# Two-layer network with SSM, Fourier, attention branches and gated feed-forward layers

A Trainium2 kernel in Tile, and a series of changes to it. Each change is traced through the code, then its result is given.

The kernel keeps the residual rows in `self.h` and, per sublayer, writes a normalised, modulated and transposed copy as the F32R pair `uhi`/`ulo`. The weights that feed `mm3` pass through `chunk`, which splits each into `hi` and `lo`, and `mm3` adds three matmul products in PSUM to recover precision. In `mixer`, the generator `main` issues projections while `interleave` steps side generators for the SSM, `fnet` and one `attention` stream per head pair. Tiles share slots by tag, such as two `kr` slots in SBUF and three `a` slots in PSUM. Recorded reads and writes of each tile give the waits between engines, and slots of a tag are handed out in the order of first writes in the code.

## The inputs

The reference program's inputs, by name, type and shape:

~~~text
x: float32 [1, 256, 1024]
c: float32 [1, 1024]
ctx: float32 [1, 256, 1024]
c_ctx: float32 [1024]
w_mod: float32 [2, 1024, 9216]
b_mod: float32 [2, 9216]
ln_g: float32 [2, 3, 1024]
ln_b: float32 [2, 3, 1024]
ffn_w_gate: float32 [2, 2, 1024, 2816]
ffn_w_up: float32 [2, 2, 1024, 2816]
ffn_w_down: float32 [2, 2, 2816, 1024]
w_in: float32 [2, 1024, 5120]
ssm_log_dt: float32 [2, 2, 16]
ssm_a_re: float32 [2, 2, 16, 64]
ssm_a_im: float32 [2, 2, 16, 64]
ssm_b_re: float32 [2, 2, 16, 64, 16]
ssm_b_im: float32 [2, 2, 16, 64, 16]
ssm_c_re: float32 [2, 2, 16, 16, 64]
ssm_c_im: float32 [2, 2, 16, 16, 64]
ssm_d: float32 [2, 256]
ssm_w_glu: float32 [2, 256, 256]
ssm_b_glu: float32 [2, 256]
na_rpb: float32 [2, 8, 15, 31]
w_br_ssm: float32 [2, 256, 1024]
w_br_fnet: float32 [2, 256, 1024]
w_br_na: float32 [2, 512, 1024]
w_out: float32 [2, 1024, 1024]
~~~

## The kernel

This version passes the check below. Parts that the changes do not touch are left out, as marked.

~~~python
from contextlib import ExitStack
import numpy as np
import concourse.bass as bass
import concourse.tile as tile
from concourse import mybir
from concourse.masks import make_identity
F32 = mybir.dt.float32
F32R = mybir.dt.float32r
I32 = mybir.dt.int32
AF = mybir.ActivationFunctionType
OP = mybir.AluOpType
D = 1024
DFF = 2816
NFF = DFF // 128
DEPTH = 2
KT = 8
LN_EPS = 1e-6
ALPHA = (2 * DEPTH) ** 0.25
TT_S = {0: 0, 1: 0, 2: 1, 3: 1}
MIXER = True
Z_PR, Z_PI, Z_T, Z_F, Z_RHO, ZN = 0, 36, 72, 200, 208, 212
class Kernel:
    def __init__(self, tc, ctx, I, out):
        self.tc, self.nc, self.I, self.out = tc, tc.nc, I, out
        E = ctx.enter_context
        P = lambda **k: E(tc.tile_pool(**k))
        self.const = P(name="const", bufs=1)
        self.wraw = P(name="wraw", bufs=3)
        self.whl = P(name="whl", bufs=4)
        self.sm = P(name="sm", bufs=6)
        self.dram = P(name="dram", bufs=1, space=bass.MemoryType.DRAM)
    def pool(self, es, name):
        return es.enter_context(self.tc.tile_pool(name=name, bufs=1, reuse_waits="tile"))
    def psum(self, es, **n):
        for k, b in n.items():
            setattr(self, "ps" + k, es.enter_context(self.tc.tile_pool(
                name="ps" + k, bufs=b, space=bass.MemoryType.PSUM, reuse_waits="tile")))
    def chunk(self, ap, n=2048):
        nc = self.nc
        res = []
        for o in range(0, n, 1024):
            m = min(1024, n - o)
            raw = self.wraw.tile([128, 1024], F32, name="raw", tag="raw")
            nc.sync.dma_start(raw[:, :m], ap[:, o:o + m])
            hi = self.whl.tile([128, 1024], F32R, name="whi", tag="whi")
            lo = self.whl.tile([128, 1024], F32R, name="wlo", tag="wlo")
            nc.scalar.copy(hi[:, :m], raw[:, :m])
            self.nlo += 1
            e = nc.gpsimd if self.pool_lo and self.nlo % self.pool_lo == 0 else nc.vector
            e.tensor_sub(lo[:, :m], raw[:, :m], hi[:, :m].bitcast(F32))
            res.append((hi, lo))
        return res
    def mm3(self, ps, a, b, start, stop):
        mm = self.nc.tensor.matmul
        mm(ps, a[0], b[0], start=start, stop=False)
        mm(ps, a[0], b[1], start=False, stop=False)
        mm(ps, a[1], b[0], start=False, stop=stop)
    def setup(self):
        nc, I, C = self.nc, self.I, self.const
        self.h = C.tile([128, 4, D], F32, name="h")
        nc.scalar.dma_start(self.h[:, 0:2], I["hx"][:, 0:2])
        nc.scalar.dma_start(self.h[:, 2:4], I["hx"][:, 2:4])
        self.ident = C.tile([128, 128], F32, name="ident")
        make_identity(nc, self.ident)
        self.gates = {}
        self.sel = C.tile([128, 2], F32, name="sel")
        nc.sync.dma_start(self.sel, I["sel"])
        cr = self.const.tile([128, KT, 32], F32, name="cr")
        nc.sync.dma_start(cr, I["cT"])
        self.cT = C.tile([128, KT, 32], F32, name="cTs")
        nc.scalar.activation(self.cT, cr, AF.Silu)
        self.bmT = C.tile([128, DEPTH, 72], F32, name="bmT")
        nc.sync.dma_start(self.bmT, I["b_modT"])
        self.modT = C.tile([128, 48, 2], F32, name="modT", bufs=2)
        self.modT = {0: self.modT}
        self.uhi = C.tile([128, KT, 512], F32R, name="uhi")
        self.ulo = C.tile([128, KT, 512], F32R, name="ulo")
        self.gdram = {}
        self.bst = {}
        self.lag, self.gw = (6, 2, 1), {}
        self.nlo, self.pool_lo = 0, 0
    def mod_chunk(self, l, n):
        nc, I = self.nc, self.I
        if l not in self.modT:
            self.modT[l] = self.const.tile([128, 48, 2], F32, name="modT", tag="modT", bufs=2)
        ps = self.psd.tile([128, 512], F32, name="pm", tag="d")
        for r in range(2):
            for hf in range(2):
                w = self.wmp.tile([128, 2, 512], F32, name="wm", tag="wm", bufs=2)
                nc.sync.dma_start(w, I["w_mod"][l, n, r, :, 2 * hf:2 * hf + 2])
                for j in range(2):
                    q = 2 * hf + j
                    nc.tensor.matmul(ps[32 * q:32 * q + 32], self.cT[:, 4 * r + q], w[:, j],
                                     start=r == 0, stop=r == 1, tile_position=(0, 32 * q))
        sb = self.sm.tile([128, 512], F32, name="msb", tag="msb", bufs=1)
        nc.scalar.copy(sb, ps)
        i, half = divmod(n, 2)
        if i % 3 != 2:
            pt = self.psd.tile([128, 4, 128], F32, name="pmt", tag="d")
            for j in range(4):
                nc.tensor.transpose(pt[:, j], sb[:, 128 * j:128 * j + 128], self.ident)
            red = self.sm.tile([128, 4, 2], F32, name="mred", tag="mred", bufs=2)
            nc.vector.tensor_reduce(red, pt.rearrange("p j (q r) -> p j r q", q=4)[:, :, 0:2, :],
                                    axis=mybir.AxisListType.X, op=OP.add)
            slot = 8 * (i - i // 3) + 4 * half
            b = self.bmT[:, l, 4 * n:4 * n + 4, None].to_broadcast([128, 4, 2])
            nc.vector.scalar_tensor_tensor(self.modT[l][:, slot:slot + 4], red, 1.0 if i % 3 == 1 else 0.0, b,
                                           op0=OP.add, op1=OP.add)
        else:
            p2 = self.psd.tile([128, 512], F32, name="pm2", tag="d")
            nc.tensor.matmul(p2[:2], self.sel, sb, start=True, stop=True)
            br = self.sm.tile([2, 512], F32, name="br", tag="br", bufs=1)
            nc.sync.dma_start(br, I["b_mod"][l:l + 1, 512 * n:512 * n + 512].to_broadcast([2, 512]))
            row = self.sm.tile([2, 512], F32, name="grow", tag="grow", bufs=1)
            nc.vector.tensor_add(row, p2[:2], br)
            if i != 5:
                nc.vector.tensor_scalar_mul(row, row, 0.5)
            if (l, i) not in self.gdram:
                self.gdram[l, i] = self.dram.tile([2, D], F32, name=f"gd{l}{i}")
            nc.sync.dma_start(self.gdram[l, i][:, 512 * half:512 * half + 512], row)
    def bn(self, tt, ch):
        if ch == 0 or tt not in self.bst:
            self.bst[tt] = self.sm.tile([128, 2, 6], F32, name="bst", tag="bst")
        self.nc.vector.bn_stats(self.bst[tt][:, ch], self.h[:, tt, 512 * ch:512 * ch + 512])
    def rsqrt(self, var, scale):
        nc = self.nc
        v = self.sm.tile([128, 4], F32, name="nv", tag="nv")
        y, yi = v[:, 2:3], v[:, 2:3].bitcast(I32)
        nc.vector.tensor_scalar(v[:, 0:1], var, scale, LN_EPS, op0=OP.mult, op1=OP.add)
        nc.vector.tensor_scalar(yi, v[:, 0:1].bitcast(I32), 1, None, op0=OP.arith_shift_right)
        nc.vector.tensor_scalar(yi, yi, -1.0, float(0x5F3759DF), op0=OP.mult, op1=OP.add)
        nc.vector.tensor_scalar(v[:, 1:2], v[:, 0:1], -0.5, None, op0=OP.mult)
        for _ in range(3):
            nc.vector.scalar_tensor_tensor(v[:, 3:4], y, v[:, 1:2], y, op0=OP.mult, op1=OP.mult)
            nc.vector.scalar_tensor_tensor(y, v[:, 3:4], 1.5, y, op0=OP.add, op1=OP.mult)
        return y
    def row_stats(self, tt):
        mv = self.sm.tile([128, 2], F32, name="mv", tag="mv")
        self.nc.vector.bn_aggr(mv, self.bst.pop(tt))
        return mv[:, 0:1], self.rsqrt(mv[:, 1:2], 1.0)
    def modulate(self, pool, l, slot, tt, nmu, rs):
        nc = self.nc
        xn = pool.tile([128, D], F32, name="xn", tag="xn", bufs=2)
        nb = self.sm.tile([128, 1], F32, name="nb", tag="nb")
        nc.vector.tensor_mul(nb, nmu, rs)
        nc.scalar.activation(xn, self.h[:, tt], AF.Identity, bias=nb, scale=rs)
        s = TT_S[tt]
        cs = slice(128 * tt, 128 * tt + 128)
        for g in range(2):
            pt = self.psd.tile([128, 4, 128], F32, name="put", tag="d")
            for j in range(4):
                nc.tensor.transpose(pt[:, j], xn[:, 128 * (4 * g + j):128 * (4 * g + j) + 128], self.ident)
            v = pool.tile([128, 4, 128], F32, name="uv", tag="uv", bufs=2)
            for j in range(4):
                k = 4 * g + j
                sh = self.modT[l][:, 8 * slot + k, s:s + 1]
                sc = self.modT[l][:, 8 * slot + 8 + k, s:s + 1]
                nc.scalar.activation(v[:, j], pt[:, j], AF.Identity, bias=sh, scale=sc)
            ks = slice(4 * g, 4 * g + 4)
            nc.vector.tensor_copy(self.uhi[:, ks, cs], v)
            nc.gpsimd.tensor_sub(self.ulo[:, ks, cs], v, self.uhi[:, ks, cs].bitcast(F32))
    def load_norm(self, pool, l, i, gate, streams):
        nc, I = self.nc, self.I
        r = {}
        for s in streams:
            t = pool.tile([128, D], F32, name=f"gbc{s}", tag=f"gbc{s}", bufs=1)
            nc.sync.dma_start(t, self.gdram[l, gate][s:s + 1, :].to_broadcast([128, D]))
            r[s] = t
        r["g"] = pool.tile([128, D], F32, name="lng", tag="lng", bufs=1)
        nc.sync.dma_start(r["g"], I["ln_g"][l, i:i + 1].to_broadcast([128, D]))
        r["b"] = pool.tile([128, D], F32, name="lnb", tag="lnb", bufs=1)
        nc.sync.dma_start(r["b"], I["ln_b"][l, i:i + 1].to_broadcast([128, D]))
        return r
    def evac(self, pool, nrm, tt, ch, ps, first, final):
        nc = self.nc
        cs = slice(512 * ch, 512 * ch + 512)
        t = pool.tile([128, 512], F32, name="ev", tag="ev", bufs=2)
        nc.vector.tensor_mul(t, ps, nrm[TT_S[tt]][:, cs])
        hh = self.h[:, tt, cs]
        if first:
            nc.vector.scalar_tensor_tensor(hh, hh, ALPHA, t, op0=OP.mult, op1=OP.add)
        else:
            nc.vector.tensor_add(hh, hh, t)
        if final:
            self.bn(tt, ch)
    def boundary(self, pool, nrm, tt, nxt):
# ... lines 187 to 189 left out
        xn = pool.tile([128, D], F32, name="xn1", tag="xn", bufs=2)
        q = sm.tile([128, 3], F32, name="q", tag="q")
# ... lines 192 to 199 left out
    def ffn(self, l, f, tiles, nxt, mid, fill):
        tc, nc, I = self.tc, self.nc, self.I
        T = 128 * len(tiles)
# ... lines 203 to 205 left out
        with ExitStack() as es:
# ... lines 207 to 209 left out
            for fh in range(2):
# ... lines 211 to 220 left out
                for ch in range(2):
                    ps = {t: self.psd.tile([128, 512], F32, name="pd", tag="d") for t in tiles}
# ... lines 223 to 225 left out
                    def step(k, t):
                        i = tiles.index(t)
                        hi, lo = ws[k]
                        self.mm3(ps[t], (gt[k][:, 0, 128 * i:128 * i + 128], gt[k][:, 1, 128 * i:128 * i + 128]),
                                 (hi, lo), start=k == 0, stop=k == 10)
# ... lines 231 to 252 left out
    def gate_up(self, pool, l, f, ff, n, T):
        nc = self.nc
        gt, W, PS = [], [], []
        for i in range(n):
            W.append(self.chunk(self.I["w_gu"][l, f, ff + i]))
            PS.append([self.psg.tile([128, 512], F32, name="p" + x, tag="g") for x in "gu"])
        parts = [(0, T)] if n == 1 else [(0, T // 2), (T // 2, T)]
        for a, b in parts:
# ... lines 261 to 263 left out
            for c in range(n):
                for kh in range(2):
                    hi, lo = W[c][kh]
                    for j in range(4):
                        k = 4 * kh + j
                        u = (self.uhi[:, k, a:b], self.ulo[:, k, a:b])
                        for i in range(2):
                            o = 512 * i + 128 * j
# ... lines 272 to 274 left out
        for pg, pu in PS:
            sg = pool.tile([128, 512], F32, name="sg", tag="sg", bufs=2)
            nc.scalar.activation(sg[:, :T], pg[:, :T], AF.Silu)
            g32 = pool.tile([128, 512], F32, name="g32", tag="g32", bufs=2)
            nc.vector.tensor_mul(g32[:, :T], sg[:, :T], pu[:, :T])
            gg = pool.tile([128, 2, 512], F32R, name="gT", tag="gT", bufs=11)
            nc.scalar.copy(gg[:, 0, :T], g32[:, :T])
            nc.vector.tensor_sub(gg[:, 1, :T], g32[:, :T], gg[:, 0, :T].bitcast(F32))
            gt.append(gg)
        return gt
    def exp_acc(self, W, out, x):
        V = self.nc.vector
        MAGIC = 12582912.0
# ... lines 288 to 306 left out
    def sincos(self, W, sn, cs, x):
        V = self.nc.vector
        MAGIC = 12582912.0
# ... lines 310 to 322 left out
        for i in range(1, 15):
            fact.append(fact[-1] * i)
        a, b = W("ta"), W("tb")
        V.tensor_scalar(a, q, 1 / fact[13], None, op0=OP.mult)
# ... lines 327 to 336 left out
        V.tensor_mul(a, a, a)
        V.tensor_scalar(cs, a, -2.0, 1.0, op0=OP.mult, op1=OP.add)
    def zoh(self):
        nc, I = self.nc, self.I
        V = nc.vector
        self.zd = self.dram.tile([DEPTH, 8, 128, ZN], F32, name="zd")
        with ExitStack() as es:
            pool = self.pool(es, "zoh")
            n = 32 * DEPTH
            def W(name, dt=F32, shape=(n,)):
                return pool.tile([128, *shape], dt, name=name, tag=name, bufs=1)
            prm = pool.tile([128, 3, n], F32, name="prm")
            nc.sync.dma_start(prm, I["ssm_a"])
            sgn = pool.tile([128, 1], F32, name="sgn")
# ... lines 351 to 365 left out
            def cmul(outr, outi, ar, ai, br, bi, k):
                x = tmp[:, :k]
                b0 = lambda z: z[:, None, :].to_broadcast([128, k, n])
                V.tensor_mul(x, ai, b0(bi))
                V.tensor_mul(outr, ar, b0(br))
                V.tensor_sub(outr, outr, x)
                V.tensor_mul(x, ai, b0(br))
                V.tensor_mul(outi, ar, b0(bi))
                V.tensor_add(outi, outi, x)
# ... lines 375 to 397 left out
            T = {}
# ... lines 399 to 402 left out
            def square():
                V.tensor_mul(t, ec, ec)
                V.tensor_mul(u, e_s, e_s)
                V.scalar_tensor_tensor(e_s, e_s, 2.0, ec, op0=OP.mult, op1=OP.mult)
                V.tensor_sub(ec, t, u)
                V.tensor_mul(t, ec, ec)
                V.tensor_mul(u, e_s, e_s)
                V.tensor_add(t, t, u)
                V.tensor_scalar(t, t, -0.5, 1.5, op0=OP.mult, op1=OP.add)
                V.tensor_mul(ec, ec, t)
                V.tensor_mul(e_s, e_s, t)
            for k in range(1, 9):
                square()
                if k >= 3:
                    c_, s_ = T["t2" if k < 6 else "t1"]
                    m = 1 << ((k - 3) % 3)
                    cmul(c_[:, m:2 * m], s_[:, m:2 * m], c_[:, :m], s_[:, :m], ec, e_s, m)
            pk = W("pk", shape=(DEPTH, 8, ZN))
            for src, off, signed in ((pr, Z_PR, 0), (pi, Z_PI, 1)):
                if signed:
                    V.tensor_scalar(src, src, sgn, None, op0=OP.mult)
                sv = src.rearrange("p j (l w e) -> p j l w e", l=DEPTH, w=8)
                for l in range(DEPTH):
                    for e in range(4):
                        s_ = sv[:, :, l, :, e].rearrange("p j w -> p w j")
                        V.tensor_copy(pk[:, l, :, off + 9 * e:off + 9 * e + 9], s_ if e < 2 else s_[:, :, ::-1])
            V.tensor_scalar(f[:, 1], f[:, 1], sgn, None, op0=OP.mult)
            for l in range(DEPTH):
                ls = slice(32 * l, 32 * l + 32)
                by_unit = lambda z: z[:, ls].rearrange("p (w e) -> p w e", w=8)
                for i, (nm, j) in enumerate((("t1", 0), ("t1", 1), ("t2", 0), ("t2", 1))):
# ... lines 434 to 436 left out
                    for a_ in range(8):
                        V.tensor_copy(pk[:, l, :, Z_T + 32 * i + a_:Z_T + 32 * i + 32:8], by_unit(src[:, a_]))
                V.tensor_copy(pk[:, l, :, Z_F:Z_F + 4], by_unit(f[:, 0]))
                V.tensor_copy(pk[:, l, :, Z_F + 4:Z_F + 8], by_unit(f[:, 1]))
                V.tensor_copy(pk[:, l, :, Z_RHO:Z_RHO + 4], by_unit(rho))
                nc.sync.dma_start(self.zd[l].rearrange("u p z -> p u z"), pk[:, l])
    def ssm_start(self, l, pool):
        nc, I = self.nc, self.I
        self.nsg = pool.tile([128, 1], F32, name="nsg")
        nc.sync.dma_start(self.nsg, I["nsgn"])
        self.msk = pool.tile([128, 64], F32, name="msk")
        nc.gpsimd.memset(self.msk, 1.0)
        nc.gpsimd.memset(self.msk[:, 0:1], 0.0)
        self.dd = pool.tile([16, 16, 16], F32, name="dd")
        dr = pool.tile([16, 16, 16], F32, name="dr", tag="x1", bufs=1)
        nc.sync.dma_start(dr.rearrange("p g c -> p (g c)"), I["ssm_d"][l:l + 1].to_broadcast([16, 256]))
        nc.gpsimd.tensor_mul(self.dd, dr, self.ident[:16, None, :16].to_broadcast([16, 16, 16]))
    def ssm_prep(self, l, pool, u):
        nc, I = self.nc, self.I
        G = nc.gpsimd
        T = lambda nm, shape, bufs=1: pool.tile(shape, F32, name=nm, tag=nm, bufs=bufs)
        prm = T("sprm", [128, 4, 4, 16], 2)
        nc.sync.dma_start(prm, I["ssm_bc"][l, u])
        Z = T("zk", [128, ZN], 2)
# ... lines 461 to 495 left out
        H = T("H", [128, 4, 64], 2)
# ... lines 497 to 499 left out
    def ssm_s1(self, l, pool, u, q):
        nc = self.nc
        T = lambda nm, shape, bufs=1: pool.tile(shape, F32, name=nm, tag=nm, bufs=bufs)
        pt = self.pss.tile([128, 4, 128], F32, name="pst", tag="s")
# ... lines 504 to 506 left out
        wb = q["wb"] = T("wb", [128, 4, 128])
        nc.scalar.copy(wb, pt)
        pk = self.pss.tile([16, 4, 8, 16], F32, name="psk", tag="s")
        for c in range(4):
            nc.tensor.matmul(pk[:, c], q["bb"][:, 0, c], q["ca"][:, c, c // 2:c // 2 + 8], start=True, stop=True)
        kk = T("kk", [16, 2, 15, 16])
        nc.scalar.copy(kk[:, :, 0:8], pk[:, 2:4])
        nc.scalar.copy(kk[:, :, 8:15], pk[:, 0:2, 1:8])
        nc.vector.tensor_add(kk[:, :, 7], kk[:, :, 7], pk[:, 0:2, 0])
        nc.vector.tensor_add(kk[:, :, 7], kk[:, :, 7], self.dd[:, 2 * u:2 * u + 2])
        kd = self.dram.tile([16, 2, 240], F32, name=f"kd{l}{u}")
# ... lines 518 to 522 left out
    def ssm_s2(self, pool, u, q, Zs):
        nc = self.nc
        V = nc.vector
        T = lambda nm, shape, bufs=1: pool.tile(shape, F32, name=nm, tag=nm, bufs=bufs)
        pu = self.pss.tile([128, 2, 64], F32, name="psu", tag="s")
        for g in range(2):
            nc.tensor.transpose(pu[:, g], Zs[:, 2 * (u % 4) + g].rearrange("n s c -> n (s c)"), self.ident[:64, :64])
        U = q["U"] = T("U", [128, 2, 64], 2)
        nc.scalar.copy(U, pu)
        yield 1
        pv = self.pss.tile([128, 4, 64], F32, name="psv", tag="s")
        for c in range(4):
# ... lines 535 to 549 left out
        H = q["H"]
# ... lines 551 to 553 left out
    def ssm_s3(self, u, q, yh, NR):
        nc = self.nc
        U, H, ca, mt = q["U"], q["H"], q["ca"], q["mt"]
        py = self.pss.tile([64, 2, 128], F32, name="psy", tag="s")
        for g in range(2):
            mm = nc.tensor.matmul
            mm(py[:NR, g], U[:, g, :NR], mt[:, g], start=True, stop=False)
            mm(py[:NR, g], H[:, g, :NR], ca[:, g, 1:9], start=False, stop=False)
            mm(py[:NR, g], H[:, 2 + g, :NR], ca[:, 2 + g, 0:8], start=False, stop=True)
        for g in range(2):
            ch = 32 * (u % 4) + 16 * g
            nc.scalar.copy(yh[:NR, :, ch:ch + 16], py[:NR, g].rearrange("n (t c) -> n t c", t=8))
    def ssm_stream(self, l, pool, zt, yS, T):
        NR = T // 8
# ... lines 568 to 570 left out
        def load(hf):
            zr = pool.tile([64, 8, 128], F32, name="zr", tag="ga", bufs=1)
            nc.sync.dma_start(zr, zv[:, :, 128 * hf:128 * hf + 128])
            Zs[hf] = pool.tile([64, 8, 8, 16], F32, name="Zs", tag="Zs", bufs=1)
            nc.scalar.copy(Zs[hf], zr.rearrange("n s (g c) -> n g s c", g=8)[:, :, ::-1])
            yh[hf] = pool.tile([64, 8, 128], F32, name="yh", tag="yh", bufs=1)
        q[0] = self.ssm_prep(l, pool, 0)
        yield self.lag[0]
        load(0)
        self.ssm_s1(l, pool, 0, q[0])
        for u in range(8):
            yield 1
            yield from self.ssm_s2(pool, u, q[u], Zs[u // 4])
            if u < 7:
                q[u + 1] = self.ssm_prep(l, pool, u + 1)
            yield self.lag[1]
            self.ssm_s3(u, q[u], yh[u // 4], NR)
            if u < 7:
                yield self.lag[2]
                self.ssm_s1(l, pool, u + 1, q[u + 1])
            if u % 4 == 3:
                yield from self.ssm_half(l, pool, yh[u // 4], yS[:, u // 4, :T], NR)
                if u == 3:
                    load(1)
        yield 1
        self.glu(l, pool, yS, T)
    def ssm_half(self, l, pool, yh, yg, NR):
        nc = self.nc
        x = yh[:NR].rearrange("n t c -> n (t c)")
        a = pool.tile([64, 1024], F32, name="ga", tag="ga", bufs=1)[:NR]
# ... lines 601 to 604 left out
        nc.vector.scalar_tensor_tensor(x, a, 1.0, x, op0=OP.add, op1=OP.mult)
        yield 1
        pt = self.pss.tile([128, 8, 64], F32, name="psyt", tag="s")
        for t in range(8):
            nc.tensor.transpose(pt[:, t, :NR], yh[:NR, t], self.ident[:NR, :NR])
        nc.scalar.activation(yg.rearrange("p (n t) -> p t n", t=8), pt[:, :, :NR], AF.Copy, scale=0.5)
    def glu(self, l, pool, yS, T):
        nc, I = self.nc, self.I
        w = pool.tile([128, 2, 256], F32, name="wglu", tag="p", bufs=3)
        nc.sync.dma_start(w, I["w_glu"][l])
        b = pool.tile([128, 2], F32, name="bglu")
        nc.sync.dma_start(b, I["b_glu"][l])
        nc.vector.tensor_scalar(b, b, 0.5, None, op0=OP.mult)
        pz = [self.pss.tile([128, 512], F32, name="psz", tag="s") for m in range(2)]
# ... lines 619 to 622 left out
        for m in range(2):
            th = pool.tile([128, 512], F32, name="gth", tag="p", bufs=3)
            nc.scalar.activation(th[:, :T], pz[m][:, :T], AF.Tanh, bias=b[:, m:m + 1], scale=0.5)
            nc.vector.scalar_tensor_tensor(yS[:, m, :T], th[:, :T], 1.0, yS[:, m, :T], op0=OP.add, op1=OP.mult)
    def fnet(self, l, pool, zf, yF, T):
        nc, I = self.nc, self.I
        cs = pool.tile([128, 256], F32, name="dft64")
        nc.sync.dma_start(cs, I["dft64"])
        big = pool.tile([128, 2, 2, 256], F32, name="dft256", tag="PT", bufs=2)
        nc.sync.dma_start(big, I["dft256"])
        for s in range(T // 256):
            A = pool.tile([128, 2, 2, 2, 128], F32, name="fA", tag="PT", bufs=2)
            for t in range(2):
                pa = self.psa.tile([128, 2, 256], F32, name="psf", tag="a")
                for c in range(2):
                    o = 256 * s + 128 * t
                    nc.tensor.matmul(pa[:, c], zf[c][:, o:o + 128], cs, start=True, stop=True)
                nc.scalar.copy(A[:, t].rearrange("p c i k -> p (c i k)"), pa.rearrange("p c k -> p (c k)"))
            yield 1
            po = self.psa.tile([128, 2, 256], F32, name="pso", tag="a")
            for c in range(2):
                for i in range(4):
                    t, j = divmod(i, 2)
                    nc.tensor.matmul(po[:, c], A[:, t, c, j], big[:, t, j], start=i == 0, stop=i == 3)
            nc.scalar.activation(yF[:, :, 256 * s:256 * s + 256], po, AF.Copy, scale=1.0 / 128)
            yield 1
    def rope(self, pool, src, dst):
        nc = self.nc
        pp = self.psa.tile([128, 512], F32, name="psr", tag="a")
        nc.tensor.matmul(pp[:, :256], self.perm, src, start=True, stop=True)
        t = pool.tile([128, 256], F32, name="rt", tag="rt", bufs=1)
        nc.gpsimd.tensor_mul(t, src, self.rcos)
        nc.vector.tensor_mul(dst, pp[:, :256], self.rsin)
        nc.vector.tensor_add(dst, dst, t)
    def softmax_x(self, l, pool, h, qt, kr, qr):
# ... lines 658 to 660 left out
        ps = self.psa.tile([128, 512], F32, name="pss_", tag="a")
        nc.tensor.matmul(ps, qr[b:b + 64, 128 * qt:128 * qt + 128], kr[b:b + 64], start=True, stop=True)
        bias = pool.tile([128, 256], F32, name="bias", tag="bias", bufs=2)
        nc.sync.dma_start(bias, I["na_bias"][l, h, qt])
        sb = pool.tile([128, 256], F32, name="sb", tag="sb", bufs=2)
        p = pool.tile([128, 512], F32, name="p", tag="p", bufs=3)
        q = sm.tile([128, 6], F32, name="aq", tag="aq")
# ... lines 668 to 677 left out
    def softmax_c(self, pool, h, kr, qr):
        nc, V = self.nc, self.nc.vector
        b = 64 * (h % 2)
        ps = self.psa.tile([128, 2, 256], F32, name="psc_", tag="a")
        for qt in range(2):
            o = 256 + 128 * qt
            nc.tensor.matmul(ps[:, qt], qr[b:b + 64, o:o + 128], kr[b:b + 64, 256:], start=True, stop=True)
        p = pool.tile([128, 512], F32, name="pc", tag="p", bufs=3)
        q = self.sm.tile([128, 6], F32, name="ac", tag="aq")
# ... lines 687 to 696 left out
    def transpose_p(self, pool, p, dst):
        nc = self.nc
        pt = self.psa.tile([128, 4, 128], F32, name="ppt", tag="a")
        for i in range(4):
            nc.tensor.transpose(pt[:, i], p[:, 128 * i:128 * i + 128], self.ident)
        nc.scalar.copy(dst, pt)
    def attention(self, l, pool, pk, pq, v, yN, pair, T):
        nc = self.nc
        kx = pool.tile([128, 256], F32, name="kx", tag="kx", bufs=2)
        kr = pool.tile([128, 512], F32, name="kr", tag="kr", bufs=2)
        qr = pool.tile([128, 512], F32, name="qr", tag="qr", bufs=2)
        nc.scalar.copy(kx, pk[:, :256])
        nc.scalar.copy(kr[:, 256:], pk[:, 256:])
        qx = pool.tile([128, 256], F32, name="qx", tag="kx", bufs=2)
        nc.scalar.activation(qx, pq[:, :256], AF.Copy, scale=0.125)
        if T == 512:
            nc.scalar.activation(qr[:, 256:], pq[:, 256:], AF.Copy, scale=0.125)
        yield 1
        self.rope(pool, kx, kr[:, :256])
        self.rope(pool, qx, qr[:, :256])
        yield 1
        jobs = []
        for hh in range(2):
            jobs += [(hh, 0), (hh, 1)] + ([(hh, 2)] if T == 512 else [])
        PT, PC, P = {}, {}, {}
        def first(j):
            hh, i = jobs[j]
            h = 2 * pair + hh
            P[j] = self.softmax_x(l, pool, h, i, kr, qr) if i < 2 else self.softmax_c(pool, h, kr, qr)
        def second(j):
            hh, i = jobs[j]
            if i < 2:
                if i == 0:
                    PT[hh] = pool.tile([128, 4, 256], F32, name="PT", tag="PT", bufs=2)
                self.transpose_p(pool, P[j], PT[hh][:, :, 128 * i:128 * i + 128])
            else:
                PC[hh] = pool.tile([128, 2, 256], F32, name="PC", tag="PC", bufs=1)
                self.transpose_p(pool, P[j], PC[hh].rearrange("p k (q c) -> p q k c", q=2))
        po = {}
        def pv(hh):
            b, c = 64 * hh, 128 * pair + 64 * hh
            if not po:
                po[0] = self.psa.tile([128, 512], F32, name="po", tag="a")
            parts = [(0, PT[hh], 4)] + ([(256, PC[hh], 2)] if T == 512 else [])
            for o, q, n in parts:
                for k in range(n):
                    nc.tensor.matmul(po[0][b:b + 64, o:o + 256], v[:, 4 - n + k, c:c + 64], q[:, k],
                                     start=k == 0, stop=k == n - 1, tile_position=(0, b))
        first(0)
        for j in range(len(jobs)):
            yield 1
            if j + 1 < len(jobs):
                first(j + 1)
            second(j)
            if j == len(jobs) // 2 - 1:
                yield 1
                pv(0)
        yield 1
        pv(1)
        nc.scalar.copy(yN[:, pair, :T], po[0][:, :T])
    @staticmethod
    def interleave(main, sides):
        live = True
        while live or sides:
            if live:
                live = next(main, 0) is None
            for x in list(sides):
                x[0] -= 1
                if x[0] <= 0 or not live:
                    x[0] = next(x[1], 0)
                    if not x[0]:
                        sides.remove(x)
    def gate_cols(self, l, d, T, stationary):
        self.gates[d] = []
        for b in range(3):
            i, c = divmod(3 * d + b, 2)
            if i not in self.gw:
                self.gw = {i: self.chunk(self.I["w_in"][l, 8 + i])}
            ps = self.psg.tile([128, 512], F32, name="pgg", tag="g")
            self.gates[d].append(ps)
            yield from stationary(self.gw[i], c, T, ps)
    def mixer(self, l, tiles, nxt, fill):
        nc, I = self.nc, self.I
        T = 128 * len(tiles)
        NR = T // 8
        W = lambda i: self.chunk(I["w_in"][l, i])
        def moving(ws, stores, tps):
            for tp in tps:
                for w, store in zip(ws, stores):
                    ps = self.psg.tile([128, 2, 256], F32, name="pgm", tag="g")
                    for t in range(2):
                        tt = 2 * tp + t
                        cs = slice(128 * tt, 128 * tt + 128)
                        for k in range(KT):
                            hi, lo = w[k // 4]
                            o = 256 * (k % 4)
                            self.mm3(ps[:, t], (self.uhi[:, k, cs], self.ulo[:, k, cs]),
                                     (hi[:, o:o + 256], lo[:, o:o + 256]), start=k == 0, stop=k == 7)
                        if t == 0:
                            yield
                    store(tp, ps)
                    yield
        def stationary(w, c, n, ps):
            for k in range(KT):
                hi, lo = w[k // 4]
                o = 256 * (k % 4) + 128 * c
                self.mm3(ps[:, :n], (hi[:, o:o + 128], lo[:, o:o + 128]),
                         (self.uhi[:, k, :n], self.ulo[:, k, :n]), start=k == 0, stop=k == 7)
                if k == 3 and n == 512:
                    yield
            yield
        with ExitStack() as eo:
            mo = self.pool(eo, f"mo{l}")
            self.psum(eo, g=3)
            yS = mo.tile([128, 2, 512], F32, name="yS")
            yF = mo.tile([128, 2, 512], F32, name="yF")
            yN = mo.tile([128, 4, 512], F32, name="yN")
            self.gates = {}
            with ExitStack() as es:
                pool = self.pool(es, f"m1{l}")
                self.psum(es, a=3, s=2)
                self.perm = pool.tile([128, 128], F32, name="perm")
                nc.sync.dma_start(self.perm, I["perm"])
                self.rcos = pool.tile([128, 256], F32, name="rcos")
                nc.sync.dma_start(self.rcos, I["rcos"])
                self.rsin = pool.tile([128, 256], F32, name="rsin")
                nc.sync.dma_start(self.rsin, I["rsin"])
                zt = self.dram.tile([512, 256], F32, name=f"zt{l}")
                v = pool.tile([128, 4, 512], F32, name="v")
                sides = []
                def store_z(tp, ps):
                    z = pool.tile([128, 2, 256], F32, name="zs", tag="zs", bufs=1)
                    nc.scalar.copy(z, ps)
                    nc.sync.dma_start(zt[256 * tp:256 * tp + 256].rearrange("(t p) c -> p t c", p=128), z)
                def store_v(i):
                    return lambda tp, ps: nc.vector.tensor_copy(
                        v[:, 2 * tp:2 * tp + 2, 256 * i:256 * i + 256], ps)
                def main():
                    ws = [W(0), W(2)]
                    self.ssm_start(l, pool)
                    sides.append([0, self.ssm_stream(l, pool, zt, yS, T)])
                    with self.tc.high_priority(offset=600):
                        for _ in moving(ws, (store_z, store_v(0)), (0,)):
                            pass
                    yield
                    yield from moving(ws, (store_z, store_v(0)), (1,))
                    w = W(1)
                    zf = []
                    for c in range(2):
                        ps = self.psg.tile([128, 512], F32, name="pgf", tag="g")
                        yield from stationary(w, c, T, ps)
                        zf.append(pool.tile([128, 512], F32, name="zf", tag="kr", bufs=2))
                        nc.scalar.copy(zf[c][:, :T], ps[:, :T])
                    sides.append([1, self.fnet(l, pool, zf, yF, T)])
                    yield from moving([W(3)], [store_v(1)], (0, 1))
                    for pair in range(4):
                        w = W(4 + pair)
                        pk = self.psg.tile([128, 512], F32, name="pgk", tag="g")
                        yield from stationary(w, 0, 512, pk)
                        pq = self.psg.tile([128, 512], F32, name="pgq", tag="g")
                        yield from stationary(w, 1, T, pq)
                        sides.append([1, self.attention(l, pool, pk, pq, v, yN, pair, T)])
                    yield from self.gate_cols(l, 0, T, stationary)
                self.interleave(main(), sides)
            with ExitStack() as es:
                outer = self.pool(es, f"m2{l}")
                self.psum(es, d=5)
                yT = outer.tile([128, 2, KT, 512], F32R, name="yT")
                with ExitStack() as e2:
                    self.merge(l, self.pool(e2, f"m3{l}"), (yS, yF, yN), yT, T, stationary)
                with ExitStack() as e2:
                    pool = self.wmp = self.pool(e2, f"m4{l}")
                    nrm = self.load_norm(pool, l, 1, 5, sorted({TT_S[t] for t in tiles}))
                    for ch in range(2):
                        w = [x for i in range(2) for x in self.chunk(I["w_out"][l, ch, i])]
                        ps = {t: self.psd.tile([128, 512], F32, name="pd", tag="d") for t in tiles}
                        def step_(k, t):
                            hi, lo = w[k // 2]
                            o = 512 * (k % 2)
                            ts = slice(128 * t, 128 * t + 128)
                            self.mm3(ps[t], (yT[:, 0, k, ts], yT[:, 1, k, ts]),
                                     (hi[:, o:o + 512], lo[:, o:o + 512]), start=k == 0, stop=k == 7)
                        if ch == 0:
                            for k in range(KT):
                                for t in tiles:
                                    step_(k, t)
                            for t in tiles:
# ... lines 884 to 894 left out
    def merge(self, l, pool, ys, yT, T, stationary):
        nc, I = self.nc, self.I
        yS, yF, yN = ys
        bh = pool.tile([128, 2, 8, 512], F32R, name="bh")
        for j in range(8):
            src = (yS[:, j] if j < 2 else yF[:, j - 2] if j < 4 else yN[:, j - 4])[:, :T]
            sc = 0.5 if j < 2 else 1.0
            nc.scalar.activation(bh[:, 0, j, :T], src, AF.Copy, scale=sc)
# ... lines 903 to 905 left out
        for d in range(KT):
            if d % 2 == 0:
                wb = self.chunk(I["w_br"][l, d // 2])
            th = pool.tile([128, 3, 512], F32, name="th", tag="th", bufs=1)
            for b, ps in enumerate(self.gates.pop(d)):
                nc.scalar.activation(th[:, b, :T], ps[:, :T], AF.Tanh, scale=0.5)
            if d + 1 < KT:
                for _ in self.gate_cols(l, d + 1, T, stationary):
                    pass
            y = pool.tile([128, 512], F32, name="ym", tag="ym", bufs=1)
            t = pool.tile([128, 512], F32, name="yt", tag="yt", bufs=1)
            for b, (j0, j1) in enumerate(spans):
                ps = self.psd.tile([128, 512], F32, name="pdb", tag="d")
# ... lines 919 to 930 left out
    def run(self):
        self.setup()
        with ExitStack() as es:
# ... lines 934 to 937 left out
            for t in range(4):
# ... lines 939 to 941 left out
                nmu = self.sm.tile([128, 1], F32, name="nmu", tag="nmu")
# ... lines 943 to 960 left out
def host(inp):
    f = lambda n: np.asarray(inp[n])
    c = np.ascontiguousarray
    A = {}
# ... lines 965 to 985 left out
    for p in range(4):
        cols.append(np.concatenate([256 + 128 * p + np.arange(128), 1536 + 128 * p + np.arange(128)]))
    gates = [2048 + b * D + d * 128 + np.arange(128) for d in range(KT) for b in range(3)]
    cols += [np.concatenate(gates[2 * i:2 * i + 2]) for i in range(12)]
    def stat(m):
        n = m.shape[2] // 256
        return c(m.reshape(DEPTH, KT, 128, n, 256).transpose(0, 3, 2, 1, 4)).reshape(DEPTH, n, 128, 2048)
# ... lines 993 to 999 left out
    def cols32(m):
        m = m.reshape(DEPTH, 2, 8, 2, *m.shape[3:])
        return np.swapaxes(m, 1, 2).reshape(DEPTH, 32, *m.shape[4:])
# ... lines 1003 to 1041 left out
def kernel(**inputs):
    import concourse.bacc as bacc
    from concourse.bass_utils import run_bass_kernel_spmd
    nc = bacc.Bacc("TRN2", target_bir_lowering=False, num_devices=1)
    arrays = host(inputs)
    I = {n: nc.dram_tensor("in_" + n, a.shape, mybir.dt.from_np(a.dtype), kind="ExternalInput").ap()
         for n, a in arrays.items()}
    out = nc.dram_tensor("out_h", (256, D), F32, kind="ExternalOutput").ap()
    with tile.TileContext(nc) as tc, ExitStack() as ctx:
        Kernel(tc, ctx, I, out).run()
    r = run_bass_kernel_spmd(nc, [{"in_" + n: a for n, a in arrays.items()}], core_ids=[0])
    return np.asarray(r.results[0]["out_h"]).reshape(1, 256, D)
~~~

## The check

Each version is built for the chip and then run in the instruction-level simulator with its race detector on. The run must end, and the outputs must be finite and agree with the reference within bounds. A version can fail by a data race (a PSUM bank conflict among them), a semaphore race, a deadlock, NaN or inf, wrong values, a read of memory that it has not written, or a refusal by the build. The simulator fills memory that was never written with NaN and refuses most reads of bytes that still belong to an earlier tile. Tile gives a tile its slot at its first write; tiles of one tag take their slots in the order in which the code first writes them, while other ready work may be reordered; a deadlock over slots is found when the kernel is built.

## Change 1, to the kernel above

~~~diff
--- before.py
+++ after.py
@@ -77,8 +77,8 @@
         self.ulo = C.tile([128, KT, 512], F32R, name="ulo")
         self.gdram = {}
         self.bst = {}
-        self.lag, self.gw = (6, 2, 1), {}
-        self.nlo, self.pool_lo = 0, 0
+        self.lag, self.gw = (3, 2, 1), {}
+        self.nlo, self.pool_lo = 0, 4
     def mod_chunk(self, l, n):
         nc, I = self.nc, self.I
         if l not in self.modT:
@@ -157,7 +157,7 @@
                 sc = self.modT[l][:, 8 * slot + 8 + k, s:s + 1]
                 nc.scalar.activation(v[:, j], pt[:, j], AF.Identity, bias=sh, scale=sc)
             ks = slice(4 * g, 4 * g + 4)
-            nc.vector.tensor_copy(self.uhi[:, ks, cs], v)
+            nc.scalar.copy(self.uhi[:, ks, cs], v)
             nc.gpsimd.tensor_sub(self.ulo[:, ks, cs], v, self.uhi[:, ks, cs].bitcast(F32))
     def load_norm(self, pool, l, i, gate, streams):
         nc, I = self.nc, self.I
~~~

The change shortens the first `self.lag` entry from 6 to 3, sends every fourth `lo` subtraction in `chunk` to `nc.gpsimd`, and writes `uhi` with `nc.scalar.copy`. Two things are to be checked: whether both `store_z` writes to `zt` are issued before `load(0)` reads it in `ssm_stream`, and whether each `hi`/`lo` and `uhi`/`ulo` pair still sums to its source whichever engine writes it.

`main` exhausts `moving` for `(0,)` in its first round, so `store_z` for `tp` 0 is issued before `ssm_stream` first runs. That stream then yields `self.lag[0]`. Its counter starts at 3, and `interleave` takes it to 2, 1 and 0 in rounds 2, 3 and 4. `moving` for `(1,)` yields after `t == 0` in round 2 and calls `store_z` in round 3. `load(0)` comes in round 4, so both writes to `zt` precede the read in the code and the read waits for both.

`nc.scalar.copy` writes `hi`, and `e.tensor_sub` subtracts the stored bytes, `hi[:, :m].bitcast(F32)`, from `raw`. With `pool_lo` at 4, every fourth half does this on `nc.gpsimd`. Its operands lie in `wraw` and `whl`, which are SBUF pools, and `modulate` already has `nc.gpsimd.tensor_sub` write an F32R tile.

`ulo` is likewise `v` minus the bytes found in `uhi`, so any rounding by the scalar copy passes into the remainder. First writes of `raw`, `whi` and `wlo` keep their order. The shorter lag also brings `glu` forward. It shares the three `p` slots with `attention`, where at most two streams at a time carry one `p` each between steps, so a slot is left for the tiles of `glu` in turn.

Verdict: it passes the check.

Result: the version passed the check.

## Change 2, on top of change 1

~~~diff
--- before.py
+++ after.py
@@ -856,6 +856,14 @@
                         pq = self.psg.tile([128, 512], F32, name="pgq", tag="g")
                         yield from stationary(w, 1, T, pq)
                         sides.append([1, self.attention(l, pool, pk, pq, v, yN, pair, T)])
+                    w = W(1)
+                    zf = []
+                    for c in range(2):
+                        ps = self.psg.tile([128, 512], F32, name="pgf", tag="g")
+                        yield from stationary(w, c, T, ps)
+                        zf.append(pool.tile([128, 512], F32, name="zf", tag="kr", bufs=2))
+                        nc.scalar.copy(zf[c][:, :T], ps[:, :T])
+                    sides.append([1, self.fnet(l, pool, zf, yF, T)])
                     yield from self.gate_cols(l, 0, T, stationary)
                 self.interleave(main(), sides)
             with ExitStack() as es:
~~~

The change adds a second `W(1)` projection into two `zf` tiles and a second `fnet` stream after the four `attention` pairs, keeping the earlier ones. Two things are to be checked: whether the new `zf` tiles can obtain `kr` slots without waiting on work queued behind them, and whether the `PT` and `psa` first writes of `fnet` and the last `attention` can all proceed in code order.

Take `T == 512`. `stationary` yields twice, so a pair spends four rounds of `interleave`, and an `attention` stream takes eleven steps. Let pair 3 start in round r; pair 2 started in r-4. The new `zf[0]` is copied in r+2 and `zf[1]` in r+4. Of the two `kr` slots, pair 2's is free after `first(5)`, its ninth step, and goes to `zf[0]`, which `fnet` then keeps. Pair 3's is held until its own `first(5)` in r+8, so `zf[1]` waits for pair 3.

`fnet` starts in r+4. Its `big` gets a `PT` slot, since pair 2's `pv(1)` reads `PT[1]` before `PC[1]`. Tag `a` has three slots. Pair 2's `po` holds one. Two `psf` tiles take the others, because `pa[:, 0]` needs only `zf[0]`; `pa[:, 1]` then waits for `zf[1]`.

The next first write on `a` is pair 2's `second(5)` in r+5, the `ppt` for `PC[1]`. `pv(1)` needs `PC[1]`, so `po` stays. Pair 3's `first(3)` queues behind that `ppt`, so its `kr` stays, `zf[1]` never arrives, and no `psf` is freed. The circle is closed.

Verdict: it deadlocks.

Result: the version deadlocked.

~~~text
DeadlockException: Deadlock detected!
Tile br_8552 (needed by I-8553, InstDMACopy from kernel.py::113) is waiting for a slot of tag 'br' (without tag= or offset=, a tile's tag is its name) of pool 'sm' (bufs=1); all of that tag's slots are held by br_8455.
Tile zf_5630 (needed by I-5631, InstTensorCopy from kernel.py::865) is waiting for a slot of tag 'kr' of pool 'm10' (bufs=2); all of that tag's slots are held by kr_5408, zf_5474.
Tile ppt_5749 (needed by I-5750, InstMatmult from kernel.py::701) is waiting for a slot of tag 'a' of pool 'psa' (bufs=3); all of that tag's slots are held by po_5549, psf_5707, psf_5711.
Tile pgg_5939 (needed by I-5940, InstMatmult from kernel.py::55) is waiting for a slot of tag 'g' of pool 'psg' (bufs=3); all of that tag's slots are held by pgf_5476, pgg_5644, pgg_5788.
[cut]
~~~

## Change 3, to the kernel above

~~~diff
--- before.py
+++ after.py
@@ -157,7 +157,7 @@
                 sc = self.modT[l][:, 8 * slot + 8 + k, s:s + 1]
                 nc.scalar.activation(v[:, j], pt[:, j], AF.Identity, bias=sh, scale=sc)
             ks = slice(4 * g, 4 * g + 4)
-            nc.vector.tensor_copy(self.uhi[:, ks, cs], v)
+            nc.scalar.copy(self.uhi[:, ks, cs], v)
             nc.gpsimd.tensor_sub(self.ulo[:, ks, cs], v, self.uhi[:, ks, cs].bitcast(F32))
     def load_norm(self, pool, l, i, gate, streams):
         nc, I = self.nc, self.I
@@ -840,6 +840,14 @@
                             pass
                     yield
                     yield from moving(ws, (store_z, store_v(0)), (1,))
+                    yield from moving([W(3)], [store_v(1)], (0, 1))
+                    for pair in range(4):
+                        w = W(4 + pair)
+                        pk = self.psg.tile([128, 512], F32, name="pgk", tag="g")
+                        yield from stationary(w, 0, 512, pk)
+                        pq = self.psg.tile([128, 512], F32, name="pgq", tag="g")
+                        yield from stationary(w, 1, T, pq)
+                        sides.append([1, self.attention(l, pool, pk, pq, v, yN, pair, T)])
                     w = W(1)
                     zf = []
                     for c in range(2):
~~~

The change moves the `uhi` copy to `nc.scalar` and inserts another `W(3)` pass and four `attention` pairs before the `zf` projection, keeping the later ones. Two things are to be checked: whether `v` and `yN` hold right values after being written twice, and whether `zf`, `fnet` and the inserted `attention` streams can obtain their `kr`, `PT` and `psa` slots in written order without a cycle.

Both `W(3)` passes multiply the same `uhi`/`ulo`, so `store_v(1)` puts the same numbers into columns 256 to 511 of `v` twice. Each pair's `yN[:, pair, :T]` is likewise rewritten from equal inputs. The repeated values are right.

Take `T == 512`: a pair costs `main` four rounds and an `attention` stream has eleven steps. Let the inserted pair 3 start in round r and pair 2 in r-4. `zf[0]` is copied in r+2 and takes the `kr` slot that pair 2 leaves after `first(5)`. `zf[1]` is copied in r+4, but the other slot is pair 3's `kr`, read until `first(5)` in r+8.

In r+4 `fnet` first writes two `psf` tiles: `pa[:, 0]` reads `zf[0]`, and `pa[:, 1]` must wait for `zf[1]`. With pair 2's `po` they fill the three `a` slots. Next on that tag, in r+5, is the `ppt` of pair 2's `second(5)`. Without it `PC[1]` is missing, `pv(1)` cannot finish and `po` is not freed. Pair 3's `first(3)` comes after that `ppt`, so `kr` stays held, `zf[1]` waits, and both `psf` tiles stay. None of these can move.

Verdict: it deadlocks.

Result: the version deadlocked.

~~~text
DeadlockException: Deadlock detected!
Tile br_9452 (needed by I-9453, InstDMACopy from kernel.py::113) is waiting for a slot of tag 'br' (without tag= or offset=, a tile's tag is its name) of pool 'sm' (bufs=1); all of that tag's slots are held by br_9355.
Tile bias_6035 (needed by I-6036, InstDMACopy from kernel.py::664) is waiting for a slot of tag 'bias' (without tag= or offset=, a tile's tag is its name) of pool 'm10' (bufs=2); all of that tag's slots are held by bias_5556, bias_5692.
Tile zf_5381 (needed by I-5382, InstTensorCopy from kernel.py::857) is waiting for a slot of tag 'kr' of pool 'm10' (bufs=2); all of that tag's slots are held by kr_5170, zf_5258.
[cut]
~~~

## Change 4, to the kernel above

~~~diff
--- before.py
+++ after.py
@@ -157,7 +157,7 @@
                 sc = self.modT[l][:, 8 * slot + 8 + k, s:s + 1]
                 nc.scalar.activation(v[:, j], pt[:, j], AF.Identity, bias=sh, scale=sc)
             ks = slice(4 * g, 4 * g + 4)
-            nc.vector.tensor_copy(self.uhi[:, ks, cs], v)
+            nc.scalar.copy(self.uhi[:, ks, cs], v)
             nc.gpsimd.tensor_sub(self.ulo[:, ks, cs], v, self.uhi[:, ks, cs].bitcast(F32))
     def load_norm(self, pool, l, i, gate, streams):
         nc, I = self.nc, self.I
~~~

The change writes `uhi` in `modulate` with `nc.scalar.copy` in place of `nc.vector.tensor_copy`. Two things are to be checked: whether the copy leaves in `uhi` an F32R value for which `ulo` is the exact remainder of `v`, and whether the write to `uhi` is ordered after earlier matmul reads and before the `nc.gpsimd.tensor_sub` that reads it.

`v` is an F32 tile in SBUF, and `uhi` is an F32R tile of `const`. After the copy, `nc.gpsimd.tensor_sub` reads `self.uhi[:, ks, cs].bitcast(F32)`, the very bytes stored, and subtracts them from `v`. `ulo` therefore receives the difference from whatever the scalar engine wrote, not from an assumed rounding. The Trainium skill (ScalarE: Activation LUTs) gives that engine fp32 internal compute and lists a plain copy among its operations. `chunk` builds `hi` with the same call into an F32R tile. The first place holds up to the rounding of `ulo` itself to F32R, which the change leaves alone.

`uhi` is one tile, rewritten in slices `ks`, `cs`. Matmuls issued earlier read it, and those reads are recorded against the tile, so the new write waits for them whether vector or scalar issues it. The write precedes `tensor_sub` in the code and overlaps its input exactly, which makes a recorded read after write from scalar to GpSimd. The four activations that fill `v[:, j]` are recorded before the copy in the same way.

No tile is added, and the first writes of `uv` and `d` stay where they were, so slots are granted in the same order.

Verdict: it passes the check.

Result: the version passed the check.
